# A change to a kernel

A Trainium2 kernel in Tile. Each change is traced through the code before it is run; then its result is given, and at the end why.

## The inputs

From the reference program:

~~~python
D_MODEL = 1024
BATCH = 1
SEQ = 512
DEPTH = 2
N_MIXERS = 2
N_GLA = (DEPTH + 1) // 2
N_NSA = DEPTH // 2
NORM_EPS = 1e-6
ROPE_THETA = 10000.0
NEG = -1e30
BIG = 1e9
GLA_HEADS = 4
GLA_DK = D_MODEL // 2 // GLA_HEADS
GLA_DV = D_MODEL // GLA_HEADS
GLA_QK = GLA_HEADS * GLA_DK
GLA_V = GLA_HEADS * GLA_DV
GLA_GATE_RANK = 16
GLA_GATE_NORMALIZER = 16.0
GLA_CHUNK = 64
GLA_IN = 2 * GLA_QK + GLA_V + GLA_GATE_RANK + GLA_V
NSA_HEADS = 16
NSA_GROUPS = 4
NSA_HPG = NSA_HEADS // NSA_GROUPS
NSA_DH = D_MODEL // NSA_HEADS
NSA_Q = NSA_HEADS * NSA_DH
NSA_KV = NSA_GROUPS * NSA_DH
CMP_BLOCK = 32
CMP_STRIDE = 16
CMP_HIDDEN = 256
SEL_BLOCK = 64
SEL_TOP = 16
WINDOW = 512
Q_BLOCK = 64
NSA_IN = NSA_Q + 6 * NSA_KV + 3 * NSA_HEADS + NSA_Q
DEPTH_2 = 1
N_HEADS = 16
HEAD_DIM = D_MODEL // N_HEADS
D_ATTN = N_HEADS * HEAD_DIM
BLOCK_Q = 128
SB_SCALE = HEAD_DIM ** -0.5
POOL_WINDOWS = (2, 4, 8, 16)
N_POOL_GROUPS = len(POOL_WINDOWS)
D_POOL = D_MODEL
IN_COLS = sum(SPLITS)
def setup_inputs(seed=0):
    out = dict(first_inputs(seed))
    for name, value in second_inputs(seed + 1).items():
        if name != "x":
            out[name + "_2"] = value
    return out
def setup_inputs(seed=0):
    import zlib
    import numpy as np
    out = dict(_drawn_inputs(seed))
    spreads = {}
    factors = {'gla_b_gk': 7.328,
     'nsa_b_gate': 8.0,
     'nsa_pe_k': 8.0,
     'nsa_pe_v': 2.81,
     'norm_gain_2': 8.0,
     'b_ada_2': 8.0,
     'pool_scale_2': 8.0}
    for name, (base, spread) in spreads.items():
        noise = np.random.default_rng([zlib.crc32(name.encode()), seed]).standard_normal(out[name].shape)
        drawn = base * np.exp(spread * noise) if base else spread * noise
        out[name] = __import__('jax').numpy.asarray(drawn.astype(out[name].dtype))
    for name, factor in factors.items():
        out[name] = (out[name] * factor).astype(out[name].dtype)
    return out
~~~

## The kernel

This version passes the check below. Parts that the changes do not touch are left out, as marked.

~~~python
import math
from contextlib import ExitStack
import numpy as np
import concourse.bass as bass
import concourse.tile as tile
from concourse import mybir
from concourse.masks import make_identity
from concourse._compat import with_exitstack
F32 = mybir.dt.float32
F32R = mybir.dt.float32r
BF16 = mybir.dt.bfloat16
I32 = mybir.dt.int32
AF = mybir.ActivationFunctionType
ALU = mybir.AluOpType
AX = mybir.AxisListType
P = 128
T = 512
D = 1024
KC = D // P
NB = T // P
EPS = 1e-6
NEG = -1e30
WINDOWS = (2, 4, 8, 16)
def nsa_steps(q_at, z_at):
    seq = [("q", 0), ("p", 0), ("cmp", 0)]
    for n in range(16):
        if n < 15:
            seq.append(("p", n + 1))
        seq.append(("pv", n))
        for g in range(4):
            if g < 3 and n == 4 * g + q_at:
                seq.append(("q", g + 1))
            if n == 4 * g + 3 and g < 3:
                seq.append(("cmp", g + 1))
            if n == min(4 * g + z_at, 15):
                seq.append(("z", g))
    return seq
SB_SLOTS = (
    ((0, 0), (("q", 1, 0), ("q", 1, 1))),
    ((0, 1), (("k", 1, 0), ("k", 1, 1))),
    ((1, 0), (("za", 0, 0), ("za", 0, 1), ("q", 2, 0))),
    ((1, 1), (("q", 2, 1), ("k", 2, 0), ("k", 2, 1))),
    ((2, 0), (("v", 2, 0), ("v", 2, 1), ("q", 3, 0))),
    ((2, 1), (("q", 3, 1), ("k", 3, 0), ("k", 3, 1))),
    ((3, 0), (("v", 3, 0), ("v", 3, 1), ("za", 1, 0))),
    ((3, 1), (("za", 1, 1), ("za", 2, 0), ("za", 2, 1))),
    (None, (("za", 3, 0), ("za", 3, 1))),
    (None, (("u", 0, 0), ("u", 0, 1))),
)
Z_FIRST = ((0, 0), (0, 1), (2, 1), (3, 0), (3, 1))
BANKS = {"pj": 2, "sc": 3, "tr": 2, "pv": 1}
BND = ((0, 2), (1, 3))
NSA_STEPS = nsa_steps(2, 7)
VEC = {}
_n = 0
for _name, _w in (("pre0", 8), ("post0", 8), ("pre1", 8), ("post1", 8), ("gain2", 8), ("pscale", 8),
# ... lines 57 to 59 left out
NVEC = _n
@with_exitstack
def tile_kernel(ctx, tc, xT, pos, vecs, w_gla, w_glr, w_gk, w_gla_out, w_nsa, w_tok, w_nsa_out, b_gate,
                pe_k, pe_v, ck1, cv1, ck2, cv2, cvec, w_ada, w_in2, pool_w, w_ba, w_bb, w_o2, out, dbg=None):
    nc = tc.nc
    V, S, G, TE = nc.vector, nc.scalar, nc.gpsimd, nc.tensor
    cp = ctx.enter_context(tc.tile_pool(name="consts", bufs=1))
    wp = ctx.enter_context(tc.tile_pool(name="weights", bufs=2))
    dp = ctx.enter_context(tc.tile_pool(name="dram", bufs=1, space=bass.MemoryType.DRAM))
    ps = ctx.enter_context(tc.tile_pool(name="psum", bufs=2, space=bass.MemoryType.PSUM))
    def f32(ap):
        return ap.bitcast(F32)
    def f32r(ap):
        return ap.bitcast(F32R)
    def dump(name, ap):
        if dbg is not None and name in dbg:
            nc.sync.dma_start(dbg[name], ap)
    S.preload_act_table_set("natural_log_exp_and_others")
    x = cp.tile([P, KC, T], F32, name="x")
    vec = cp.tile([P, NVEC], F32, name="vec")
    nc.sync.dma_start(vec, vecs)
    def load_x(c, t0):
        nc.sync.dma_start(x[:, c:c + 2, t0:t0 + 256], xT[:, c:c + 2, t0:t0 + 256])
    def vc(name, i=0):
        o = VEC[name][0] + i
        return vec[:, o:o + 1]
    ones = cp.tile([P, P], F32, name="ones")
    V.memset(ones, 1.0)
    ident = cp.tile([P, P], F32, name="ident")
    make_identity(nc, ident)
    ident_b = cp.tile([P, P], BF16, name="ident_b")
    V.tensor_copy(ident_b, ident)
    neg = cp.tile([P, P], BF16, name="neg")
    negs = cp.tile([P, P], BF16, name="negs")
# ... lines 94 to 97 left out
    hH = cp.tile([P, KC, T], F32R, name="hH")
    hL = cp.tile([P, KC, T], F32R, name="hL")
    mod = cp.tile([P, 24], F32, name="mod")
    norms = ctx.enter_context(ExitStack())
    npl = norms.enter_context(tc.tile_pool(name="norms", bufs=1, side="right"))
    def open_norms():
        nonlocal npl
        npl = norms.enter_context(tc.tile_pool(name="norms", bufs=1, side="right"))
    def load_unit(src, u, n=256, pool=None):
        hi = (pool or wp).tile([P, KC, n], F32R, tag="wh", name="w_hi")
        lo = (pool or wp).tile([P, KC, n], F32R, tag="wl", name="w_lo")
        h = n // 2
        for j in range(2):
            raw = wp.tile([P, KC, h], F32, tag="wr", name="w_raw", bufs=2)
            nc.sync.dma_start(raw, src[2 * u + j])
            s = slice(j * h, j * h + h)
            S.copy(hi[:, :, s], raw)
            V.tensor_sub(lo[:, :, s], raw, f32(hi[:, :, s]))
        return hi, lo
    ORDER = [(w_gla, u) for u in (8, 0, 2, 5, 6, 1, 3, 9, 10)]
    ORDER += [(w_gla_out, 0), (w_gla_out, 1), None, (w_tok, 0), (w_tok, 1)]
    ORDER += [(w_nsa, u) for u in (4, 7, 5, 6)]
    ORDER += [(w_nsa, st_[1] + (8 if st_[0] == "z" else 0)) for st_ in NSA_STEPS if st_[0] in ("q", "z")]
    ORDER += [(w_nsa_out, 0), (w_nsa_out, 1), None]
    ORDER += [(w_in2, 8), (w_in2, 9), None]
    base = {"q": 0, "k": 4, "v": 8, "za": 12, "u": 16}
    ORDER += [(w_in2, base[kd_] + g_) for _, prs_ in SB_SLOTS for kd_, g_, j_ in prs_ if j_ == 0]
    ORDER += [(w_in2, u) for u in (17, 20, 18, 21, 19, 22, 23)]
# ... lines 126 to 130 left out
    def prefetch(depth=1):
        while len(ahead) < depth and ORDER and ORDER[0]:
            o_ = ORDER.pop(0)
            ahead.append((o_, load_unit(*o_, n=280 if o_[0] is w_tok else 256)))
    def unit(src, u):
        prefetch()
        o_, t_ = ahead.pop(0)
        assert o_[0] is src and o_[1] == u
        prefetch()
        return t_
    def go_on():
        ORDER.pop(0)
        prefetch()
    def psum(tag):
        return ps.tile([P, 512], F32, tag=tag, name="ps_" + tag, bufs=BANKS[tag])
    def proj_feat(unit, j, p, aH, aL, m=P, t0=0, tn=T):
        wh, wl = unit
        s = slice(j * P, j * P + m)
        ts = slice(t0, t0 + tn)
        for k in range(KC):
            TE.matmul(p[:m, :tn], wh[:, k, s], aH[:, k, ts], start=(k == 0), stop=False)
            TE.matmul(p[:m, :tn], wh[:, k, s], aL[:, k, ts], start=False, stop=False)
            TE.matmul(p[:m, :tn], wl[:, k, s], aH[:, k, ts], start=False, stop=(k == KC - 1))
    def feat_pieces(unit, j, p, aH, aL):
        wh, wl = unit
        s = slice(j * P, j * P + P)
        for k in range(KC):
            TE.matmul(p, wh[:, k, s], aH[:, k], start=(k == 0), stop=False)
            TE.matmul(p, wh[:, k, s], aL[:, k], start=False, stop=False)
            TE.matmul(p, wl[:, k, s], aH[:, k], start=False, stop=(k == KC - 1))
            if k % 2:
                yield
    def tok_pieces(unit, tb, p, n, aH, aL):
        wh, wl = unit
        s = slice(tb * P, tb * P + P)
        for k in range(KC):
            TE.matmul(p[:, :n], aH[:, k, s], wh[:, k, :n], start=(k == 0), stop=False)
            TE.matmul(p[:, :n], aH[:, k, s], wl[:, k, :n], start=False, stop=False)
            TE.matmul(p[:, :n], aL[:, k, s], wh[:, k, :n], start=False, stop=(k == KC - 1))
            if k % 4 == 3:
                yield
    def proj_feats(jobs, aH, aL, t0, tn):
        ts = slice(t0, t0 + tn)
        for k in range(KC):
            for (wh, wl), j, p in jobs:
                s = slice(j * P, j * P + P)
                TE.matmul(p[:, :tn], wh[:, k, s], aH[:, k, ts], start=(k == 0), stop=False)
                TE.matmul(p[:, :tn], wh[:, k, s], aL[:, k, ts], start=False, stop=False)
                TE.matmul(p[:, :tn], wl[:, k, s], aH[:, k, ts], start=False, stop=(k == KC - 1))
    def proj_toks(jobs, aH, aL):
        for k in range(KC):
            for (wh, wl), tb, p, n in jobs:
                s = slice(tb * P, tb * P + P)
                TE.matmul(p[:, :n], aH[:, k, s], wh[:, k, :n], start=(k == 0), stop=False)
                TE.matmul(p[:, :n], aH[:, k, s], wl[:, k, :n], start=False, stop=False)
                TE.matmul(p[:, :n], aL[:, k, s], wh[:, k, :n], start=False, stop=(k == KC - 1))
    HALVES = (0, 256)
    def rsqrt(v, n):
        y = npl.tile([P, 4], F32, tag="rsy", name="rsy", bufs=2)[:, :n]
        t = npl.tile([P, 4], F32, tag="rst", name="rst", bufs=2)[:, :n]
        h = npl.tile([P, 4], F32, tag="rsh", name="rsh", bufs=2)[:, :n]
        V.tensor_scalar(t.bitcast(I32), v.bitcast(I32), 1, None, op0=ALU.logical_shift_right)
        V.tensor_scalar(y.bitcast(I32), t.bitcast(I32), -1, 0x5F3759DF, op0=ALU.mult, op1=ALU.add)
        V.tensor_scalar(h, v, -0.5, None, op0=ALU.mult)
        for _ in range(3):
            V.tensor_mul(t, y, y)
            V.tensor_mul(t, t, h)
            V.scalar_tensor_tensor(y, t, 1.5, y, op0=ALU.add, op1=ALU.mult)
        return y
    class Squares:
        def __init__(self, tag, pool_adds=()):
            self.tag = tag
            self.pool_adds = pool_adds
            self.acc = npl.tile([P, 256], F32, tag="acc" + tag, name="acc", bufs=2)
        def add(self, c, src, **kw):
            if c == 0:
                S.activation(self.acc, src, AF.Square, **kw)
                return
            q = npl.tile([P, 256], F32, tag="sq" + self.tag, name="sq", bufs=2)
            S.activation(q, src, AF.Square, **kw)
            (G if c in self.pool_adds else V).tensor_add(self.acc, self.acc, q)
        def rstd(self):
            p = psum("tr")
            for b in range(2):
                TE.matmul(p[:, b:b + 1], self.acc[:, b * P:(b + 1) * P], ones[:, 0:1], start=True, stop=True)
            v = npl.tile([P, 2], F32, tag="rsv", name="rsv", bufs=2)
            V.tensor_scalar(v, p[:, 0:2], 1.0 / D, EPS, op0=ALU.mult, op1=ALU.add)
            return rsqrt(v, 2)
    def spread(y):
        r = psum("tr")
        for b in range(2):
            d = npl.tile([P, P], F32, tag="rsd", name="rsd", bufs=2)
            V.tensor_scalar(d, ident, y[:, b:b + 1], None, op0=ALU.mult)
            TE.matmul(r[:, b * P:(b + 1) * P], ones, d, start=True, stop=True)
        return r[:, :256]
    def split_h(c, ts, tmp):
        S.copy(hH[:, c, ts], tmp)
        V.tensor_sub(hL[:, c, ts], tmp, f32(hH[:, c, ts]))
    def scaled_split(c, ts, gain):
        S.activation(hH[:, c, ts], x[:, c, ts], AF.Copy, scale=gain)
        V.scalar_tensor_tensor(hL[:, c, ts], x[:, c, ts], gain, f32(hH[:, c, ts]), op0=ALU.mult, op1=ALU.subtract)
    rc = cp.tile([P, NB], F32, name="rc")
    rT = cp.tile([P, T], F32, name="rT")
    def row_scales(t0, sq):
        y = sq.rstd()
        V.tensor_copy(rc[:, t0 // P:t0 // P + 2], y)
        S.copy(rT[:, t0:t0 + 256], spread(y))
    def reload(pool, src, c, ts):
        r = pool.tile([P, 2, 256], F32, tag="xr", name="xr", bufs=2)
        nc.sync.dma_start(r, src[:, c:c + 2, ts])
        return r
    def boundary(wsrc, gain, xsrc, gain2, mods=None, keep=None):
        for t0 in HALVES:
            for c in range(KC):
                split_h(c, slice(t0, t0 + 256), x[:, c, t0:t0 + 256])
        with tc.tile_pool(name="wout", bufs=2) as pool:
            us = [unit(wsrc, u) for u in range(2)] + [load_unit(wsrc, u, pool=pool) for u in (2, 3)]
            go_on()
            def out(t0, sq, m0):
                ts = slice(t0, t0 + 256)
                jobs = [(us[m // 2], m % 2, psum("sc") if m0 % 4 else psum("pj")) for m in range(m0, m0 + 2)]
                proj_feats(jobs, hH, hL, t0, 256)
                for m in range(m0, m0 + 2):
                    p = jobs[m - m0][2]
                    sq.add(m, p[:, :256])
                    S.activation(x[:, m, ts], p[:, :256], AF.Copy, scale=vc(gain, m))
            def post(t0, sq):
                ts = slice(t0, t0 + 256)
                r = spread(sq.rstd())
                sq = Squares("x")
                for c in range(KC):
                    if c % 2 == 0:
                        xo = reload(pool, xsrc, c, ts)
                    tmp = npl.tile([P, 256], F32, tag="ntmp", name="ptmp", bufs=2)
                    V.tensor_mul(tmp, x[:, c, ts], r)
                    (G if c % 2 else V).tensor_add(x[:, c, ts], xo[:, c % 2], tmp)
                    if mods is None:
                        scaled_split(c, ts, vc(gain2, c))
                    sq.add(c, x[:, c, ts])
                if keep is not None:
                    nc.sync.dma_start(keep[:, :, ts], x[:, :, ts])
                return sq
            def pre(t0, sq):
                if mods is None:
                    row_scales(t0, sq)
                    return
                ts = slice(t0, t0 + 256)
                r = spread(sq.rstd())
                for c in range(KC):
                    tmp = npl.tile([P, 256], F32, tag="ntmp", name="ntmp", bufs=2)
                    V.tensor_mul(tmp, x[:, c, ts], r)
                    S.activation(tmp, tmp, AF.Identity, scale=mods[0][:, c:c + 1], bias=mods[1][:, c:c + 1])
                    split_h(c, ts, tmp)
# ... lines 284 to 287 left out
            for i in range(4):
                if i == BND[mods is None][0]:
                    sqx = post(0, sqo)
                if i == BND[mods is None][1]:
                    pre(0, sqx)
                out(256, sqo2, 2 * i)
            sqx = post(256, sqo2)
        if mods is None:
            return lambda: pre(256, sqx)
        pre(256, sqx)
    OFF = [0, 128, 384, 768]
    BOTH = (((0,), (1,)), ((0,), (1,)), ((0, 1),), ((0, 1),))
    def turned(pool, ws, kb, es):
        n = T - kb * P
        pt = psum("tr")
        for j, e in enumerate(es):
            for qb in range(kb, NB):
                o = j * n + (qb - kb) * P
                TE.transpose(pt[:, o:o + P], ws[e][:, OFF[qb] + kb * P:OFF[qb] + (kb + 1) * P], ident)
        m = len(es) * n
        ph = pool.tile([P, T], F32R, tag="PTh", name="PTh", bufs=2)
        pl = pool.tile([P, T], F32R, tag="PTl", name="PTl", bufs=2)
        S.copy(ph[:, :m], pt[:, :m])
        V.tensor_sub(pl[:, :m], pt[:, :m], f32(ph[:, :m]))
        return [(e, (ph[:, j * n:(j + 1) * n], pl[:, j * n:(j + 1) * n])) for j, e in enumerate(es)]
    trig = ExitStack()
    tpl = trig.enter_context(tc.tile_pool(name="trig", bufs=1))
    cosT = tpl.tile([P, T], F32, name="cosT")
    sinT = tpl.tile([P, T], F32, name="sinT")
    def rope_tables(after):
        with tc.tile_pool(name="rope", bufs=1) as rp:
            pi_ = rp.tile([P, T], I32, name="pos_i")
            nc.sync.dma_start(pi_, pos.partition_broadcast(P))
            ang = rp.tile([P, T], F32, name="ang")
# ... lines 322 to 324 left out
            MAGIC = 12582912.0
# ... lines 326 to 329 left out
            LIM = 3.1415925
            for dst, quarter in ((sinT, 0.0), (cosT, 0.25)):
                kk = rp.tile([P, T], F32, tag="kk", name="kk")
# ... lines 333 to 335 left out
                rr = rp.tile([P, T], F32, tag="rr", name="rr")
# ... lines 337 to 345 left out
    amul = cp.tile([P, 8], F32, name="amul")
    def ada_steps(ap_, after):
        cb = ap_.tile([P, D], F32, name="cb")
# ... lines 349 to 351 left out
        for j in range(24):
            wt = ap_.tile([P, D], F32, tag="wada", name="wada", bufs=2)
# ... lines 354 to 365 left out
    with tc.tile_pool(name="gla", bufs=1) as gp:
        w_hi = wp.tile([P, KC, 272], F32R, tag="wh", name="w_hi")
        w_lo = wp.tile([P, KC, 272], F32R, tag="wl", name="w_lo")
        raws = [wp.tile([P, KC, 136], F32, tag="wr", name="w_raw", bufs=2) for _ in range(2)]
# ... lines 370 to 384 left out
        wgk = gp.tile([16, 512], F32, name="wgk")
        nc.sync.dma_start(wgk, w_gk)
        keep = gp.tile([P, 8, 64], F32, name="keep")
        G.memset(keep, 1.0)
        G.memset(keep[:, :, 0:1], 0.0)
        glrT = gp.tile([16, T], F32, name="glrT")
        GV = [gp.tile([P, NB, 256], F32, tag="gv", name="gv", bufs=2) for h in range(2)]
# ... lines 392 to 395 left out
        uz0 = load_unit(w_gla, 7, pool=early.enter_context(tc.tile_pool(name="gla_first", bufs=1)))
        prefetch()
        def gla_v(h, uv, gv, tbs, then=lambda: None):
# ... lines 399 to 402 left out
            for _, tb, pv, _ in jobs:
                V.tensor_scalar(gv[:, tb], pv[:, :256], rc[:, tb:tb + 1], None, op0=ALU.mult)
                if h == 0:
                    gl = gp.tile([P, 16], F32, tag="gl", name="gl", bufs=2)
# ... lines 407 to 420 left out
        AT = [gp.tile([P, P], F32, name="aT%d" % i) for i in range(2)]
        for t_ in AT:
            G.memset(t_[64:128, 0:64], 0.0)
        B = {}
        def gla_decay(h):
            pu = psum("sc")
            TE.matmul(pu, wgk[:, h * P:(h + 1) * P], glrT, start=True, stop=True)
            e1 = gp.tile([P, T], F32, tag="e1", name="e1", bufs=2)
# ... lines 429 to 431 left out
            ls = gp.tile([P, T], F32, tag="ls", name="ls", bufs=2)
            V.tensor_scalar(ls, pu, vc("bgk", h), 0.0, op0=ALU.add, op1=ALU.min)
            V.tensor_sub(ls, ls, e1)
            b = gp.tile([P, 8, 64], F32, tag="b", name="b", bufs=4)
# ... lines 436 to 439 left out
        ON = {}
        def gla_q(h, uq):
            b = B[h]
            ex = gp.tile([P, T], F32, tag="ex", name="ex", bufs=2)
# ... lines 444 to 447 left out
            qe = gp.tile([P, NB, 3, 64], F32, tag="qe", name="qe", bufs=2)
# ... lines 449 to 453 left out
            dec = gp.tile([P, NB, 2], F32, tag="dec", name="dec", bufs=2)
            S.activation(dec.rearrange("p a b -> p (a b)"), b[:, :, 63], AF.Exp, scale=1.0 / 16)
            V.tensor_mul(qe[:, :, 2], qe[:, :, 0], dec[:, :, 0:1].to_broadcast([P, NB, 64]))
            db = gp.tile([P, NB], F32, tag="db", name="db", bufs=2)
            V.tensor_mul(db, dec[:, :, 0], dec[:, :, 1])
            return qe, dec, db
        def gla_k(h, uk, dec):
            b = B[h]
            ex2 = gp.tile([P, T], F32, tag="ex", name="ex2", bufs=2)
            S.activation(ex2, b.rearrange("p c i -> p (c i)"), AF.Exp, scale=-1.0 / 16)
            G.tensor_mul(ex2, ex2, rT)
            ex3 = gp.tile([P, 8, 64], F32, tag="ex3", name="ex3", bufs=2)
# ... lines 466 to 471 left out
            kk = gp.tile([P, NB, 3, 64], F32, tag="kk", name="kk", bufs=2)
            kb = gp.tile([P, NB, 2, 64], F32, tag="kb", name="kb", bufs=2)
# ... lines 474 to 479 left out
        def gla_z(h, uz=None):
            uz = uz or unit(w_gla, 7 + h)
            for j in range(2):
                pz = psum("pj")
                proj_feat(uz, j, pz, hH, hL)
                V.tensor_mul(gz[:, 2 * h + j], pz, rT)
        def gla_core(h, gv):
            qe, dec, db = HQ[h]
            kk, kb = HK[h]
            St = gp.tile([P, 256], F32, tag="St", name="St", bufs=2)
            on = gp.tile([P, NB, 256], F32, tag="on", name="on", bufs=4)
            ss = gp.tile([P, NB], F32, tag="ss", name="ss", bufs=2)
            for a in range(NB):
# ... lines 493 to 505 left out
                scr = gp.tile([P, 256], F32, tag="scr", name="scr", bufs=2)
                S.activation(scr, po[:, :256], AF.Square, accum_out=ss[:, a:a + 1])
                V.tensor_copy(on[:, a], po[:, :256])
                if a < NB - 1:
                    pt = psum("tr")
                    TE.transpose(pt[:, :P], kb[:, a].rearrange("p b i -> p (b i)"), ident)
                    kt = gp.tile([P, P], F32, tag="kt", name="kt", bufs=2)
# ... lines 513 to 515 left out
                    Sn = gp.tile([P, 256], F32, tag="St", name="St", bufs=2)
# ... lines 517 to 526 left out
        def gla_gate(h):
            on = ON[h]
            zz = gz[:, 2 * h:2 * h + 2].rearrange("p a t -> p (a t)")
            S.activation(zz, zz, AF.Silu)
            for j in range(2):
                pt = psum("tr")
                for a in range(NB):
                    TE.transpose(pt[:, a * P:(a + 1) * P], on[:, a, j * P:(j + 1) * P], ident)
                c = 2 * h + j
                V.scalar_tensor_tensor(gz[:, c], pt, vc("hnorm", j), gz[:, c], op0=ALU.mult, op1=ALU.mult)
# ... lines 537 to 543 left out
        steps = ada_steps(adas.enter_context(tc.tile_pool(name="ada", bufs=1)), gz[:, 3, T - 1:T])
        def ada(n):
            for _ in range(n):
                next(steps, None)
        HQ, HK = {}, {}
        for g in range(2):
# ... lines 550 to 562 left out
            if g == 0:
                for h in (0, 1):
                    gla_gate(h)
                for h in (2, 3):
                    gv = gp.tile([P, NB, 256], F32, tag="gv", name="gv", bufs=2)
# ... lines 568 to 580 left out
    x1d = dp.tile([P, KC, T], F32, name="x1d")
    rest = boundary(w_gla_out, "post0", xT, "pre1", keep=x1d)
    dump("x1", x[:])
    with tc.tile_pool(name="nsa", bufs=1) as gp:
        bg = gp.tile([P, 48], F32, name="bg")
        nc.sync.dma_start(bg, b_gate.partition_broadcast(P))
        cmask = gp.tile([P, NB, 32], F32, name="cmask")
# ... lines 588 to 590 left out
        rv = gp.tile([P, 1], F32, name="rv")
        G.memset(rv, 1.0)
        G.affine_select(rv, rv, pattern=[[0, 1]], compare_op=ALU.is_ge, fill=0.0, base=-31, channel_multiplier=1)
        K2 = gp.tile([P, 4, 2, T], F32R, name="K2")
        kcm = gp.tile([P, 2, 4, P], F32, name="kcm")
        G.memset(kcm, 0.0)
        vv = gp.tile([P, NB, 2, 4, 2, 64], F32R, name="vv")
        vcm = gp.tile([P, 4, 4, 2, 64], F32R, name="vcm")
        G.memset(f32(vcm[:]), 0.0)
        gates = gp.tile([P, NB, 48], F32, name="gates")
# ... lines 601 to 622 left out
        def rope(p1, p2):
            r1 = gp.tile([P, T], F32, tag="r1", name="r1")
            r2 = gp.tile([P, T], F32, tag="r2", name="r2")
            tm = gp.tile([P, T], F32, tag="rtm", name="rtm", bufs=2)
            V.tensor_mul(r1, p1, cosT)
            tm2 = gp.tile([P, T], F32, tag="rtm", name="rtm2", bufs=2)
            V.tensor_mul(tm2, p1, sinT)
            V.tensor_mul(tm, p2, sinT)
            V.tensor_mul(r2, p2, cosT)
            V.tensor_sub(r1, r1, tm)
            V.tensor_add(r2, r2, tm2)
            return r1, r2
        def stack(r1, r2, i):
            t_ = gp.tile([64, T], F32, tag="stk", name="stk", bufs=2)
            for n, r in enumerate((r1, r2)):
                nc.sync.dma_start(t_[32 * n:32 * n + 32], r[32 * i:32 * i + 32])
            return t_
        def rope_unit(i):
            u = unit(w_nsa, i)
            p1 = psum("pj")
            proj_feat(u, 0, p1, hH, hL)
            p2 = psum("pj")
            proj_feat(u, 1, p2, hH, hL)
            return rope(p1, p2)
        with tc.tile_pool(name="cmp", bufs=1) as xp:
            def load_w1(src, m):
                t_ = xp.tile([P, 16, P], F32, tag="cw1", name="cw1", bufs=2)
                nc.sync.dma_start(t_, src[m])
                return t_
            w1k = [load_w1(ck1, m) for m in range(2)]
            STK = []
            for which, ped in enumerate((pe_k, pe_v)):
                st = xp.tile([P, 4, T], F32, tag="cst", name="cst", bufs=1)
# ... lines 656 to 667 left out
                pe = xp.tile([P, 16], F32, tag="pe", name="pe", bufs=2)
                nc.sync.dma_start(pe, ped)
                stp = xp.tile([P, 16, 4, 31], F32, tag="csp", name="csp", bufs=2)
# ... lines 671 to 675 left out
            def compress(which, w1s, w2d):
                stp = STK[which]
                hid = xp.tile([P, 2, 4, 32], F32, tag="hid", name="hid", bufs=2)
# ... lines 679 to 686 left out
                w2 = xp.tile([P, 2, 256 if which == 0 else 64], F32, tag="cw2%d" % which, name="cw2")
# ... lines 688 to 717 left out
        with tc.tile_pool(name="nsa_at", bufs=1) as tp:
            QS = {}
            QL = [tp.tile([P, T], F32R, name="Q2s%d" % i) for i in range(4)]
            for t_ in QL:
                G.memset(f32(t_[64:128]), 0.0)
            def nsa_q(g):
                r1, r2 = rope_unit(g)
                Q = []
# ... lines 726 to 728 left out
                sc = tp.tile([P, T], F32, tag="cmp", name="csc", bufs=3)
                S.copy(sc, pc)
                for i in range(4):
                    t_ = stack(r1, r2, i)
                    q = tp.tile([P, T], F32R, tag="Q2", name="Q2", bufs=4)
# ... lines 734 to 739 left out
            def nsa_cmp(g):
# ... lines 741 to 744 left out
                Pc = tp.tile([P, NB, 4, 32], F32, tag="cmp", name="Pc", bufs=3)
# ... lines 746 to 749 left out
                st1 = tp.tile([P, 16], F32, tag="st1", name="st1")
# ... lines 751 to 753 left out
                st2 = tp.tile([P, NB, 4], F32, tag="st2", name="st2")
# ... lines 755 to 764 left out
                PcH = tp.tile([P, T], F32R, tag="cmp", name="PcH", bufs=3)
                S.copy(PcH, pt2)
                PcL = tp.tile([P, T], F32R, tag="cmp", name="PcL", bufs=3)
                V.tensor_sub(PcL, pt2, f32(PcH[:]))
                return PcH, PcL
            def nsa_p(g, i):
                h = 4 * g + i
                q, qs = QS[g][0][i]
                pbs = [tp.tile([P, 1280], F32, tag="PB", name="PB", bufs=4) for _ in range(2)]
                sm = tp.tile([P, NB, 2], F32, tag="sm", name="sm", bufs=4)
                nmx = tp.tile([P, NB, 2], F32, tag="nmx", name="nmx", bufs=4)
                for qb in range(NB):
                    n = P * (qb + 1)
                    s = slice(qb * P, (qb + 1) * P)
                    if qb < 2:
                        p = psum("sc")
                        pp = p[:, :2 * n].rearrange("p (b n) -> p b n", b=2)
                        TE.matmul(pp, q[:, s], K2[:, g, :, 0:n], start=True, stop=False)
                        TE.matmul(pp, qs[:, s], K2[:, g, :, 0:n], start=False, stop=False)
                        TE.matmul(pp[:, :, n - P:n], ident_b, neg[:, None, :].to_broadcast([P, 2, P]),
                                  start=False, stop=True)
                        parts = [(pp[:, b], b) for b in range(2)]
                        V.tensor_reduce(nmx[:, qb], pp, axis=AX.X, op=ALU.max, negate=True)
                    else:
                        parts = []
                        for b in range(2):
                            p = psum("sc")
                            TE.matmul(p[:, :n], q[:, s], K2[:, g, b, 0:n], start=True, stop=False)
                            TE.matmul(p[:, :n], qs[:, s], K2[:, g, b, 0:n], start=False, stop=False)
                            TE.matmul(p[:, n - P:n], ident_b, neg, start=False, stop=True)
                            V.tensor_reduce(nmx[:, qb, b:b + 1], p[:, :n], axis=AX.X, op=ALU.max, negate=True)
                            parts.append((p[:, :n], b))
                    for pp_, b in parts:
                        S.activation(pbs[b][:, OFF[qb]:OFF[qb] + n], pp_, AF.Exp, bias=nmx[:, qb, b:b + 1],
# ... lines 799 to 801 left out
                for qb in range(NB):
                    for b in range(2):
                        o = slice(OFF[qb], OFF[qb] + P * (qb + 1))
                        G.tensor_scalar(pbs[b][:, o], pbs[b][:, o], sm[:, qb, b:b + 1], 0.0, op0=ALU.mult,
                                        op1=ALU.add)
                return pbs
            def nsa_pv(g, i, pbs, PcT):
                pv = psum("pv")
                for kb in range(NB):
                    for es in BOTH[kb]:
                        for b, pair in turned(tp, pbs, kb, es):
                            for p_ in pair:
                                first, last = (kb, b) == (0, 0) and p_ is pair[0], (kb, b) == (NB - 1, 1)
                                TE.matmul(pv[:, kb * P:], vv[:, kb, b, g].rearrange("p e d -> p (e d)"), p_,
                                          start=first, stop=last and p_ is pair[1])
                    if kb == 0:
                        for p_ in PcT:
                            TE.matmul(pv, vcm[:, g, i].rearrange("p e d -> p (e d)"), p_, start=False, stop=False)
                c = 2 * g + i // 2
                o = 64 * (i % 2)
                S.copy(x[o:o + 64, c], pv[64:128, :])
                V.tensor_add(x[o:o + 64, c], x[o:o + 64, c], pv[0:64, :])
            def nsa_z(g):
                u = unit(w_nsa, 8 + g)
                for j in range(2):
                    c = 2 * g + j
                    p = psum("pj")
                    proj_feat(u, j, p, hH, hL)
                    zz = tp.tile([P, T], F32, tag="cmp", name="zz", bufs=3)
                    V.tensor_mul(zz, p, rT)
                    S.activation(zz, zz, AF.Silu)
                    V.tensor_mul(x[:, c], x[:, c], zz)
            PB, PC = {}, {}
            for kind, n in NSA_STEPS:
# ... lines 836 to 841 left out
                elif kind == "p":
                    PB[n] = nsa_p(n // 4, n % 4)
                else:
                    nsa_pv(n // 4, n % 4, PB[n], PC[n // 4])
        dump("nsa_og", x[:])
    trig.close()
    open_norms()
    x2d = dp.tile([P, KC, T], F32, name="x2d")
# ... lines 850 to 852 left out
    with tc.tile_pool(name="sb_qk", bufs=1) as qp, tc.tile_pool(name="sb_v", bufs=2) as vp, ExitStack() as later:
        gp = None
        zero = vp.tile([P, 1], F32, name="zero", bufs=1)
        G.memset(zero, 0.0)
        TQ, TK, SV = {}, {}, {}
        QL = [qp.tile([P, T], F32R, name="SQs%d" % i) for i in range(6)]
        for t_ in QL:
            G.memset(f32(t_[64:128]), 0.0)
        def sb_split_v(g, tb, p):
            if g not in SV:
                SV[g] = vp.tile([P, NB, 4, 2, 64], F32R, tag="SV", name="SV", bufs=2)
            p = p[:, :256].rearrange("p (i d) -> p i d", i=4)
            S.copy(SV[g][:, tb, :, 0], p)
            V.tensor_sub(SV[g][:, tb, :, 1], p, f32(SV[g][:, tb, :, 0]))
        def sb_vs(uvs, t0):
            tbs = (t0 // P, t0 // P + 1)
            jobs = [(uvs[g], tb, psum("sc") if g else psum("pj"), 256) for g in range(2) for tb in tbs]
            for js in (jobs,) if t0 else (jobs[:2], jobs[2:]):
                proj_toks(js, hH, hL)
            for i, (_, tb, p, _) in enumerate(jobs):
                sb_split_v(i // 2, tb, p)
        def sb_q(g, j, p, t0=0, tn=T):
            ts = slice(t0, t0 + tn)
            for e in range(2):
                pe_ = p[64 * e:64 * e + 64, :tn]
                if t0 == 0:
                    TQ[g, 2 * j + e] = (qp.tile([P, T], F32R, tag="SQ", name="SQ", bufs=6),
                                        QL[(4 * g + 2 * j + e) % 6])
                q, qs = TQ[g, 2 * j + e]
                S.activation(q[0:64, ts], pe_, AF.Copy, scale=0.125)
                V.scalar_tensor_tensor(qs[0:64, ts], pe_, 0.125, f32(q[0:64, ts]), op0=ALU.mult, op1=ALU.subtract)
                S.copy(q[64:128, ts], f32(q[0:64, ts]))
        def sb_k(g, j, p, t0=0, tn=T):
            ts = slice(t0, t0 + tn)
            for e in range(2):
                pe_ = p[64 * e:64 * e + 64, :tn]
                if t0 == 0:
                    TK[g, 2 * j + e] = qp.tile([P, T], F32R, tag="SK", name="SK", bufs=6)
                k_ = TK[g, 2 * j + e]
                S.copy(k_[0:64, ts], pe_)
                V.tensor_sub(k_[64:128, ts], pe_, f32(k_[0:64, ts]))
        done = set()
        def sb_za(g, j, p):
            c = 2 * g + j
            zt = gp.tile([P, T], F32, tag="zt", name="zt", bufs=2)
            S.activation(zt, p, AF.Sigmoid)
            assert ((g, j) in done) == ((g, j) not in Z_FIRST)
            if (g, j) in done:
                V.tensor_mul(zt, p, zt)
                V.tensor_mul(x[:, c], x[:, c], zt)
            else:
                V.tensor_mul(x[:, c], p, zt)
            done.add((g, j, "z"))
        UNIT, UP = {}, []
        def sb_proj(kind, g, j):
            if j == 0:
                UNIT[kind] = unit(w_in2, base[kind] + g)
            if kind == "v":
                for tb in (2 * j, 2 * j + 1):
                    p = psum("pj")
                    yield from tok_pieces(UNIT[kind], tb, p, 256, hH, hL)
                    sb_split_v(g, tb, p)
                return
            p = psum("pj")
            for n_, _ in enumerate(feat_pieces(UNIT[kind], j, p, hH, hL)):
                if n_ < 3:
                    yield
            if kind == "u":
                UP.append(p)
            else:
                {"q": sb_q, "k": sb_k, "za": sb_za}[kind](g, j, p)
            yield
        W = {}
        def sb_w(g, pr):
            w = gp.tile([P, 2, 1280], F32, tag="SW", name="SW", bufs=2)
            W[g, pr] = w
            for qb in range(NB):
                n = P * (qb + 1)
                s = slice(qb * P, (qb + 1) * P)
                for es in ((0, 1),) if qb < 2 else ((0,), (1,)):
                    m = len(es)
                    p = psum("sc")[:, :m * n].rearrange("p (e n) -> p e n", e=m)
                    for j, e in enumerate(es):
                        (q, qs), k_ = TQ[g, 2 * pr + e], TK[g, 2 * pr + e]
                        TE.matmul(p[:, j], q[:, s], k_[:, 0:n], start=True, stop=False)
                        TE.matmul(p[:, j], qs[:, s], k_[:, 0:n], start=False, stop=False)
                        TE.matmul(p[:, j, n - P:n], ident_b, negs, start=False, stop=True)
                    sg = gp.tile([P, T], F32, tag="sg", name="sg",
                                 bufs=3)[:, :m * n].rearrange("p (e n) -> p e n", e=m)
                    be = gp.tile([P, T], F32, tag="be", name="be",
                                 bufs=2)[:, :m * n].rearrange("p (e n) -> p e n", e=m)
                    S.activation(be, p, AF.Sigmoid, scale=-1.0)
                    S.activation(sg, p, AF.Sigmoid)
                    sf = SF.pop(0)
                    SF.append(sf)
                    for j in range(m):
                        V.tensor_tensor_scan(sf[:, j, T - n:T][:, ::-1], be[:, j][:, ::-1],
                                             zero[:, 0:1].to_broadcast([P, n]), 1.0, ALU.mult, ALU.add)
                    G.tensor_mul(w[:, es[0]:es[-1] + 1, OFF[qb]:OFF[qb] + n], sg, sf[:, 0:m, T - n + 1:T + 1])
                    yield
        def sb_pv():
            last = None
            for g in range(4):
                for pr in range(2):
                    c = 2 * g + pr
                    dst = gp.tile([P, T], F32, tag="zt", name="ov", bufs=2) if (g, pr) in Z_FIRST else x[:, c]
                    for e in range(2):
                        pv = psum("pv")
                        for kb in range(NB):
                            with tc.high_priority(400):
                                (_, pair), = turned(gp, [W[g, pr][:, e_] for e_ in range(2)], kb, (e,))
                            yield
                            if last:
                                last()
                            yield
                            def last(g=g, pr=pr, c=c, dst=dst, e=e, kb=kb, pv=pv, pair=pair):
                                for p_ in pair:
                                    TE.matmul(pv[:, kb * P:], SV[g][:, kb, 2 * pr + e].rearrange("p e d -> p (e d)"),
                                              p_, start=(kb == 0 and p_ is pair[0]),
                                              stop=(kb == NB - 1 and p_ is pair[1]))
                                if kb < NB - 1:
                                    return
                                s = slice(64 * e, 64 * e + 64)
                                S.copy(dst[s], pv[64:128, :])
                                V.tensor_add(dst[s], dst[s], pv[0:64, :])
                                if e:
                                    done.add((g, pr))
                                    if (g, pr) in Z_FIRST:
                                        assert (g, pr, "z") in done
                                        G.tensor_mul(x[:, c], dst, x[:, c])
            yield
            last()
        uvs = [unit(w_in2, 8 + g) for g in range(2)]
        with tc.tile_pool(name="sb_first", bufs=2) as fp:
            uq, uk = load_unit(w_in2, 0, pool=fp), load_unit(w_in2, 4, pool=fp)
            go_on()
            for t0 in HALVES:
                sb_vs(uvs, t0)
                for u, to in ((uq, sb_q), (uk, sb_k)):
                    for j in range(2):
                        p = psum("pj")
                        proj_feat(u, j, p, hH, hL, t0=t0, tn=256)
                        to(0, j, p, t0, 256)
        gp = later.enter_context(tc.tile_pool(name="sb", bufs=1))
        SF = [gp.tile([P, 2, T + 1], F32, name="SF%d" % i) for i in range(2)]
        for sf in SF:
            G.memset(sf[:, :, T:T + 1], 1.0)
        pvs = sb_pv()
        with tc.manual_schedule(engines={mybir.EngineType.PE}):
            for n, (pair, prs) in enumerate(SB_SLOTS):
                scores = sb_w(*pair) if pair else iter(())
                projs = (None for pr_ in prs for _ in sb_proj(*pr_))
                if n == 2:
                    next(pvs)
                for i in range(8):
                    if n > 1 and (n, i) != (2, 0):
                        next(pvs, None)
                    next(scores, None)
                    for _ in range(4 * len(prs) * (i + 1) // 8 - 4 * len(prs) * i // 8):
                        next(projs)
                    if n > 1:
                        next(pvs, None)
                for _ in projs:
                    pass
            for _ in pvs:
                pass
        dump("sb_og", x[:])
    with tc.tile_pool(name="br", bufs=1) as gp:
        pH = gp.tile([P, KC, T], F32R, name="pH")
        pL = gp.tile([P, KC, T], F32R, name="pL")
        aH = gp.tile([P, KC, T], F32R, name="aH")
        aL = gp.tile([P, KC, T], F32R, name="aL")
        icnt = gp.tile([P, 16], F32, name="icnt")
        G.iota(icnt, pattern=[[1, 16]], base=1, channel_multiplier=0, allow_small_or_imprecise_dtypes=True)
        V.reciprocal(icnt, icnt)
        DD, PW = {}, {}
        def pool_diff(g, ready=None):
            win = WINDOWS[g]
            uu = None if ready else unit(w_in2, 16 + g)
            pw = gp.tile([P, 2, 256], F32, tag="zt", name="pw", bufs=4)
            nc.sync.dma_start(pw, pool_w[:, g])
            dH = gp.tile([P, 2, T], F32R, tag="dH", name="dH", bufs=2)
            dL = gp.tile([P, 2, T], F32R, tag="dL", name="dL", bufs=2)
            for j in range(2):
                p = ready[j] if ready else psum("pj")
                if not ready:
                    proj_feat(uu, j, p, hH, hL)
                u0 = gp.tile([P, T], F32, tag="zt", name="u0", bufs=4)
# ... lines 1041 to 1043 left out
                while sh < win:
                    nx = gp.tile([P, T], F32, tag="us", name="us", bufs=3)
# ... lines 1046 to 1049 left out
                d = gp.tile([P, T], F32, tag="us", name="ud", bufs=3)
# ... lines 1051 to 1053 left out
                V.tensor_sub(d[:, :win], d[:, :win], u0[:, :win])
                S.copy(dH[:, j], d)
                V.tensor_sub(dL[:, j], d, f32(dH[:, j]))
            pwh = gp.tile([P, 2, 256], F32R, tag="pwh", name="pwh")
            pwl = gp.tile([P, 2, 256], F32R, tag="pwl", name="pwl")
            S.copy(pwh, pw)
            V.tensor_sub(pwl, pw, f32(pwh[:]))
            DD[g] = dH, dL, pwh, pwl
        def pool_out(g):
            dH, dL, pwh, pwl = DD[g]
            uz = unit(w_in2, 20 + g)
            for j in range(2):
# ... lines 1066 to 1068 left out
                zt = gp.tile([P, T], F32, tag="zt", name="zt", bufs=4)
                S.activation(zt, p, AF.Sigmoid)
                V.tensor_mul(zt, p, zt)
                pm = psum("sc")
                js = slice(j * P, (j + 1) * P)
                for k in range(2):
                    TE.matmul(pm, pwh[:, k, js], dH[:, k], start=(k == 0), stop=False)
                    TE.matmul(pm, pwh[:, k, js], dL[:, k], start=False, stop=False)
                    TE.matmul(pm, pwl[:, k, js], dH[:, k], start=False, stop=(k == 1))
                V.scalar_tensor_tensor(zt, pm, vc("pscale", c), zt, op0=ALU.mult, op1=ALU.mult)
                S.copy(pH[:, c], zt)
                V.tensor_sub(pL[:, c], zt, f32(pH[:, c]))
        for g in range(4):
            pool_diff(g, None if g else UP)
            if g:
                pool_out(g - 1)
        pool_out(3)
        for c in range(KC):
            S.copy(aH[:, c], x[:, c])
            V.tensor_sub(aL[:, c], x[:, c], f32(aH[:, c]))
        def merge(src_m, src_w, oH, oL, add):
            for i in range(4):
                um = unit(w_in2, src_m + i)
                sgs = []
                for j in range(2):
                    p = psum("pj")
                    proj_feat(um, j, p, hH, hL)
                    sg = gp.tile([P, T], F32, tag="zt", name="sgm", bufs=4)
                    S.activation(sg, p, AF.Sigmoid)
                    sgs.append(sg)
                uw = unit(src_w, i)
                for j in range(2):
# ... lines 1101 to 1103 left out
                    if add:
                        V.tensor_mul(sg, p2, sg)
                        V.tensor_add(x[:, m], x[:, m], sg)
                    else:
                        V.tensor_mul(x[:, m], p2, sg)
        merge(28, w_bb, pH, pL, False)
        merge(24, w_ba, aH, aL, True)
    for t0 in HALVES:
        for c in range(KC):
            split_h(c, slice(t0, t0 + 256), x[:, c, t0:t0 + 256])
    open_norms()
    with tc.tile_pool(name="wout", bufs=2) as pool:
        us = [unit(w_o2, u) for u in range(2)] + [load_unit(w_o2, u, pool=pool) for u in (2, 3)]
        for t0 in HALVES:
            ts = slice(t0, t0 + 256)
            sq = Squares("o")
            for m in range(KC):
# ... lines 1121 to 1132 left out
def _units(w, n=P):
    w = np.asarray(w)
    k, m = w.shape
    return np.ascontiguousarray(w.reshape(k // P, P, m // n, n).transpose(2, 1, 0, 3))
def _fm(v):
    return np.asarray(v).reshape(-1, P).T
def layout(inp):
    f = {k: np.asarray(v) for k, v in inp.items()}
    a = {}
    a["xT"] = np.ascontiguousarray(f["x"][0].T.reshape(KC, P, T).transpose(1, 0, 2))
    a["pos"] = np.ascontiguousarray(f["positions"][0].astype(np.int32, copy=False))
    inv = np.float32(10000.0) ** (-np.arange(0, 64, 2, dtype=np.float32) / np.float32(64))
    parts = {"pre0": f["pre_norm"][0], "post0": f["post_norm"][0], "pre1": f["pre_norm"][1],
             "post1": f["post_norm"][1], "gain2": f["norm_gain_2"][0], "pscale": f["pool_scale_2"][0],
             "fgain": f["final_gain_2"], "bada": f["b_ada_2"][0], "bgk": f["gla_b_gk"][0],
             "hnorm": f["gla_head_norm"][0], "inv": np.tile(inv, 4)}
# ... lines 1149 to 1155 left out
    def rot(cols):
        c = cols.reshape(D, 4, 2, 32).transpose(0, 2, 1, 3)
        return c.reshape(D, 256)
# ... lines 1159 to 1182 left out
ARGS = ["xT", "pos", "vecs", "w_gla", "w_glr", "w_gk", "w_gla_out", "w_nsa", "w_tok", "w_nsa_out", "b_gate",
        "pe_k", "pe_v", "ck1", "cv1", "ck2", "cv2", "cvec", "w_ada", "w_in2", "pool_w", "w_ba", "w_bb", "w_o2"]
def kernel(**inputs):
# ... lines 1186 to 1190 left out
    for name in ARGS:
        arrays[f"in_{name}_dram"] = a[name]
        args.append(nc.dram_tensor(f"in_{name}_dram", a[name].shape, mybir.dt.from_np(a[name].dtype),
                                   kind="ExternalInput").ap())
    args.append(nc.dram_tensor("out_0_dram", (P, KC, T), F32, kind="ExternalOutput").ap())
    with tile.TileContext(nc) as tc:
        tile_kernel(tc, *args)
    r = run_bass_kernel_spmd(nc, [arrays], core_ids=[0])
# ... lines 1199 to 1201 left out
~~~

## The check

Each version is built for the chip and then run in the instruction-level simulator with its race detector on. The run must end, and the outputs must be finite and agree with the reference within bounds. A version can fail by a data race, a semaphore race, a deadlock, NaN or inf, wrong values, a read of memory that it has not written, or a refusal by the build. The simulator fills memory that was never written with NaN and refuses most reads of bytes that still belong to an earlier tile. Tile gives a tile its slot at its first write; tiles of one tag take their slots in the order in which the code first writes them, while other ready work may be reordered; a deadlock over slots is found when the kernel is built.

## Change 1, to the kernel above

~~~diff
--- before.py
+++ after.py
@@ -103,6 +103,8 @@
     def open_norms():
         nonlocal npl
         npl = norms.enter_context(tc.tile_pool(name="norms", bufs=1, side="right"))
+    splits = None
+    step = 0
     def load_unit(src, u, n=256, pool=None):
         hi = (pool or wp).tile([P, KC, n], F32R, tag="wh", name="w_hi")
         lo = (pool or wp).tile([P, KC, n], F32R, tag="wl", name="w_lo")
@@ -110,10 +112,19 @@
         for j in range(2):
             raw = wp.tile([P, KC, h], F32, tag="wr", name="w_raw", bufs=2)
             nc.sync.dma_start(raw, src[2 * u + j])
-            s = slice(j * h, j * h + h)
-            S.copy(hi[:, :, s], raw)
-            V.tensor_sub(lo[:, :, s], raw, f32(hi[:, :, s]))
+            def split(s=slice(j * h, j * h + h), raw=raw):
+                S.copy(hi[:, :, s], raw)
+                V.tensor_sub(lo[:, :, s], raw, f32(hi[:, :, s]))
+            if splits is None:
+                split()
+            else:
+                splits.append((step + 2 + j, split))
         return hi, lo
+    def run_splits(all_=False):
+        while splits and (all_ or splits[0][0] <= step):
+            splits.pop(0)[1]()
+            if not all_:
+                return
     ORDER = [(w_gla, u) for u in (8, 0, 2, 5, 6, 1, 3, 9, 10)]
     ORDER += [(w_gla_out, 0), (w_gla_out, 1), None, (w_tok, 0), (w_tok, 1)]
     ORDER += [(w_nsa, u) for u in (4, 7, 5, 6)]
@@ -134,6 +145,7 @@
             ahead.append((o_, load_unit(*o_, n=280 if o_[0] is w_tok else 256)))
     def unit(src, u):
         prefetch()
+        run_splits(True)
         o_, t_ = ahead.pop(0)
         assert o_[0] is src and o_[1] == u
         prefetch()
@@ -951,21 +963,24 @@
                     G.tensor_mul(w[:, es[0]:es[-1] + 1, OFF[qb]:OFF[qb] + n], sg, sf[:, 0:m, T - n + 1:T + 1])
                     yield
         def sb_pv():
-            last = None
+            last, PV = None, {}
             for g in range(4):
                 for pr in range(2):
                     c = 2 * g + pr
-                    dst = gp.tile([P, T], F32, tag="zt", name="ov", bufs=2) if (g, pr) in Z_FIRST else x[:, c]
                     for e in range(2):
-                        pv = psum("pv")
                         for kb in range(NB):
-                            with tc.high_priority(400):
-                                (_, pair), = turned(gp, [W[g, pr][:, e_] for e_ in range(2)], kb, (e,))
+                            (_, pair), = turned(gp, [W[g, pr][:, e_] for e_ in range(2)], kb, (e,))
                             yield
                             if last:
                                 last()
                             yield
-                            def last(g=g, pr=pr, c=c, dst=dst, e=e, kb=kb, pv=pv, pair=pair):
+                            def last(g=g, pr=pr, c=c, e=e, kb=kb, pair=pair):
+                                if kb == 0:
+                                    PV["pv"] = psum("pv")
+                                    if e == 0:
+                                        PV["to"] = gp.tile([P, T], F32, tag="zt", name="ov",
+                                                           bufs=2) if (g, pr) in Z_FIRST else x[:, c]
+                                pv, dst = PV["pv"], PV["to"]
                                 for p_ in pair:
                                     TE.matmul(pv[:, kb * P:], SV[g][:, kb, 2 * pr + e].rearrange("p e d -> p (e d)"),
                                               p_, start=(kb == 0 and p_ is pair[0]),
@@ -998,13 +1013,17 @@
         for sf in SF:
             G.memset(sf[:, :, T:T + 1], 1.0)
         pvs = sb_pv()
-        with tc.manual_schedule(engines={mybir.EngineType.PE}):
+        E = mybir.EngineType
+        splits = []
+        with tc.manual_schedule(engines={E.PE, E.DVE, E.Activation, E.Pool}):
             for n, (pair, prs) in enumerate(SB_SLOTS):
                 scores = sb_w(*pair) if pair else iter(())
                 projs = (None for pr_ in prs for _ in sb_proj(*pr_))
                 if n == 2:
                     next(pvs)
                 for i in range(8):
+                    step += 1
+                    run_splits()
                     if n > 1 and (n, i) != (2, 0):
                         next(pvs, None)
                     next(scores, None)
@@ -1016,6 +1035,8 @@
                     pass
             for _ in pvs:
                 pass
+            run_splits(True)
+        splits = None
         dump("sb_og", x[:])
     with tc.tile_pool(name="br", bufs=1) as gp:
         pH = gp.tile([P, KC, T], F32R, name="pH")
~~~

### Trace

1. The hunks in order.
 a. `splits = None`, `step = 0`: two locals of `tile_kernel`.
 b. `load_unit`: the hi/lo split of each raw half (tags `wr`, `wh`, `wl`) becomes a closure, run at once or queued with `step + 2 + j`; `run_splits` is added.
 c. `unit` drains the queue before its pop.
 d. `sb_pv`: `psum("pv")` and the `zt` tile for `dst` move into `last`, at `kb == 0`; `tc.high_priority(400)` around `turned` goes.
 e. `tc.manual_schedule` now covers PE, DVE, Activation and Pool, not PE alone; `splits` becomes a list.
 f. The slot loop counts `step` and calls `run_splits()`; the queue is drained at the end and `splits` is reset.

2. Names. `splits = []` and `step += 1` stand in the body of `tile_kernel`, the scope that the nested functions read, so no `nonlocal` is needed. `split` binds `s` and `raw` as defaults, and `hi`, `lo` belong to one call of `load_unit`. With `splits` at None, `while splits and ...` ends at once.

3. Is a weight read before its split? The unit q1 is loaded by `go_on()` while `splits` is None, so it is split at once. The first `unit` inside the region pops q1 and prefetches k1, whose splits are queued. The next `unit` runs `run_splits(True)` before the pop, so k1's `hi` and `lo` are written before any matmul names them. In the last slot, `unit` for u0 prefetches (w_in2, 17), and the final `run_splits(True)` writes it. Each read has its writer ahead of it.

4. Do `wh`, `wl` and `wr` have room in program order? The split of unit N+1 comes after `unit` for N was called, when all pieces of N-1 have been traced, because the j = 0 and j = 1 pieces of a unit run in succession. Two `wh` slots hold N and N+1. The raw DMAs of N+1 follow both splits of N, so two `wr` slots suffice.

5. The moved `pv`. BANKS gives `pv` one slot. `last` for kb = 3 emits `S.copy(dst[s], pv[64:128, :])` and the add, and the next `last`, with kb = 0, opens the new tile. `PV["to"]` is set at e = 0 and kept through e = 1. One `ov` and one `sb_za` tile fit the two `zt` slots, and each `sb_za` tile is finished within its call. This part closes.

6. The widened manual order needs a rule: on each of the four engines, an instruction now waits behind everything traced earlier on that engine. A tile's first write must therefore not need a release that comes from an instruction stuck behind it. Short-lived tags first. `tr`: `turned` evacuates in the same call. `PTh`/`PTl`, two slots: `turned(k+1)` follows `last(k-1)`, leaving only k alive. `pj`: one tile at a time, and two kept for `UP` in the final slot. `sc`, `be`, `sg`: written and consumed within one step of `sb_w`. All of these fit.

7. A long-lived tag is `SW`, `w = gp.tile([P, 2, 1280], F32, tag="SW", name="SW", bufs=2)`. Slot n = 0 writes W(0,0) and n = 1 writes W(0,1), filling both slots, and no `pvs` step has run yet. Slot n = 2 writes W(1,0), a third tile, so it needs W(0,0)'s slot. When is W(0,0) last read?
 Pair (0,0) takes 8 calls of `turned` (e = 0, 1 by kb = 0..3), with two yields each. The `next(pvs)` before the loop runs call 0. At i = 0 the first `next` is skipped and the later one reaches the second yield. At i = 1 the first `next` runs call 1, and so on to i = 7, which runs call 7 (e = 1, kb = 3). W(0,0) is thus free only after the transposes of n = 2, i = 7.

8. The first write of W(1,0) is `G.tensor_mul(w[...], sg, sf...)` in the first `next(scores)` of n = 2, i = 0. Is that a mere stall of Pool? `sb_w` yields six times: qb 0, qb 1, then two each for qb 2 and qb 3. Score groups 1 to 6 fall in i = 0..5.
 Group 1 uses the first `SF` tile and group 2 the second, through `SF.pop(0)` and `SF.append(sf)`. Group 3 (i = 2, qb = 2, e = 0, n = 384) takes the first again. Its scan writes `sf[:, 0, 128:512]`, while group 1's `G.tensor_mul` reads `sf[:, 0:2, 385:513]`. These overlap, so the scan must wait for group 1's multiply, which waits for W(0,0)'s slot.

9. The consequence on DVE. The scan is on the Vector engine, now in traced order. Everything traced behind it stays behind it, including `V.tensor_sub(pl[:, :m], ...)` of call 3, traced at i = 3. `last` for that call, traced after call 4 (i = 4), multiplies by `pair`, which contains `pl`. PE is in traced order too, so it stops at that matmul and never reaches call 7 at i = 7, whose transposes free W(0,0). The ring is: G multiply of group 1, W(0,0)'s slot, PE call 7, PE `last` of call 3, V subtraction of `pl`, V scan of group 3, G multiply of group 1.

10. Why did the earlier form escape? Only PE was in traced order. DVE and Activation could take `turned`'s copy and subtraction ahead of the blocked scan. The scores still fit: three `sg` tiles absorb groups 1 to 3 and three `sc` banks hold groups 4 to 6, exactly the six traced before slot 3. PE could therefore reach call 7. The new order removes that freedom on DVE. Activation would also stop, at the fourth `sg` with three slots held. The counts agree with a passing predecessor.

11. Could an omitted line break the ring? `sb_w`, `sb_pv`, `turned` and the slot loop are printed in full; the omitted functions lie outside the region. The implementation of `manual_schedule` is not printed; the ring rests on its keeping traced order for the named engines, which is how the earlier PE use reads.

12. Weighing. Deferred splits and the moved `pv` and `zt` tiles close. The cycle over `SW` with two buffers is met in slot n = 2 on every schedule that respects the four engines' order, and no data is computed past it. Slots are assigned while the kernel is built, so the forecast is a deadlock found there.

Verdict before the run: it deadlocks (chance of passing: 6 in 100).

### Result

The version deadlocked.

~~~text
DeadlockException: Deadlock detected!
Tile SW_7970 (needed by I-7984, InstTensorTensor from kernel.py::963) is waiting for a slot of tag 'SW' (without tag= or offset=, a tile's tag is its name) of pool 'sb' (bufs=2); all of that tag's slots are held by SW_7675, SW_7820.
Tile w_raw_8159 (needed by I-8160, InstDMACopy from kernel.py::114) is waiting for a slot of tag 'wr' of pool 'weights' (bufs=2); all of that tag's slots are held by w_raw_7989, w_raw_8157.
Tile sg_8078 (needed by I-8081, InstActivation from kernel.py::957) is waiting for a slot of tag 'sg' (without tag= or offset=, a tile's tag is its name) of pool 'sb' (bufs=3); all of that tag's slots are held by sg_7978, sg_8013, sg_8049.
If the tiles on a line above must be live at the same time, raise bufs= for their tag or give some of them another tag.
  line 1217, in kernel: with tile.TileContext(nc) as tc:
~~~

## Trying a fix

Steps 7 to 9 found it: SW_7970 is W(1,0), needed by the Pool multiply I-7984 while SW_7675 and SW_7820 hold both buffers; the `wr` and `sg` lines follow. The readers must come before the third tile, so `sb_pv` starts one slot earlier and `Z_FIRST` follows that order.

~~~diff
--- before.py
+++ after.py
@@ -48,5 +48,5 @@
     (None, (("u", 0, 0), ("u", 0, 1))),
 )
-Z_FIRST = ((0, 0), (0, 1), (2, 1), (3, 0), (3, 1))
+Z_FIRST = ((0, 1), (3, 1))
 BANKS = {"pj": 2, "sc": 3, "tr": 2, "pv": 1}
 BND = ((0, 2), (1, 3))
@@ -1020,15 +1020,15 @@
                 scores = sb_w(*pair) if pair else iter(())
                 projs = (None for pr_ in prs for _ in sb_proj(*pr_))
-                if n == 2:
+                if n == 1:
                     next(pvs)
                 for i in range(8):
                     step += 1
                     run_splits()
-                    if n > 1 and (n, i) != (2, 0):
+                    if n > 0 and (n, i) != (1, 0):
                         next(pvs, None)
                     next(scores, None)
                     for _ in range(4 * len(prs) * (i + 1) // 8 - 4 * len(prs) * i // 8):
                         next(projs)
-                    if n > 1:
+                    if n > 0:
                         next(pvs, None)
                 for _ in projs:
~~~

Slot n now reads the weights of slot n-1, finished at i = 5, and the eighth `turned` call precedes slot n+1, so two `SW` buffers suffice in traced order without more space. `SV`, `SQ` and `SK` releases still come first. The risk is the gate order: pair (0,0) finishes before its gate at slot 2, i = 2, while (0,1) and (3,1) finish one slot after theirs. A hidden scheduling ring elsewhere remains possible but less likely than a pass. Chance of passing: 84 in 100.

The patched version passed the check.

The run confirms that starting `sb_pv` one slot earlier, with `Z_FIRST` to match, clears the deadlock with two `SW` buffers; the patched version was not run on a chip. The patch cures the fault for the check and keeps the whole change. It gives up one slot of slack between scores and their transposes, and of the `sb_pv` work slot 9 keeps only the final `last`. The hunks were not tested apart.

## Why change 1 failed

The rule comes from the code and the message. Under a traced order on several engines, the first write to a reused slot must not be traced ahead of the old tile's last read when work that leads to that read is queued behind the write, or behind other work that waits for it, as DVE's scan of group 3 does here through `SF`. In the passing kernel only PE kept traced order, so DVE could take `turned`'s subtraction ahead of the blocked scan, and PE could reach the transposes that free the buffer.

On a chip. The build stops while the instructions are being ordered, so no program exists and nothing reaches a chip.

The trace in hindsight. The cause was reached: step 7 decided it, with steps 8 and 9 closing the ring, and step 10 foresaw the stop at the fourth `sg`. Step 3 is false in "the final `run_splits(True)` writes it": `unit` for u0 is called at i = 0 of the last slot, so the splits of (w_in2, 17) are queued for step + 2 and step + 3 and run by `run_splits()` at i = 2 and i = 3. That slip does not touch the finding. The `wr` line of the message was not forecast; likely it is a consequence, since the unit's second split, at i = 3, also lies behind the blocked scan. Step 11 rests on `manual_schedule`, whose code is not printed; the deadlock and the pass of the patched version agree with that reading.

To carry over. When more engines are put under traced order, find for each long-lived tag the first write that needs a reused slot, and check that the last read of the old tile is traced before it, or does not depend on anything queued behind it or behind work on another engine that waits for it.
